# Two-layer modulated transformer with three token mixers and Strassen feed-forward blocks

A Trainium2 kernel in Tile, and a series of changes to it. Each change is traced through the code, then its result is given.

`build` walks two layers, each a feed-forward block, a mixer of three attention branches and a second feed-forward block, over feature-major tiles of 512 tokens. Weights arrive by DMA in `raw` tiles and are split into `hi` and `lo` F32R parts on ScalarE and VectorE (GpSimd where `pool` is set), and `mm3` multiplies them by split activations with three matmuls into a PSUM bank. For the blocks in `STRASSEN`, `ff_sevens` forms seven products per pair of tiles; `topup`, `casts` and `subs` move the weights through eight raw buffers. A clock in Python (`tick`, `at`, `fillq`) sets the order in which instructions are written, and Tile adds the semaphores and gives the slots of each tag.

## The inputs

The reference program's inputs, by name, type and shape:

~~~text
x: float32 [1, 256, 1024]
c: float32 [1, 1024]
ctx: float32 [1, 256, 1024]
c_ctx: float32 [1024]
ada_w: float32 [2, 1024, 9216]
ada_b: float32 [2, 9216]
norm_gain: float32 [2, 3, 1024]
ffn1_w1: float32 [2, 1024, 2816]
ffn1_w3: float32 [2, 1024, 2816]
ffn1_w2: float32 [2, 2816, 1024]
ffn2_w1: float32 [2, 1024, 2816]
ffn2_w3: float32 [2, 1024, 2816]
ffn2_w2: float32 [2, 2816, 1024]
w_in: float32 [2, 1024, 6816]
mla_q_norm: float32 [2, 384]
mla_w_qb: float32 [2, 384, 768]
mla_kv_norm: float32 [2, 256]
mla_w_kvb: float32 [2, 256, 1024]
diff_lambda: float32 [2, 4, 64]
diff_norm: float32 [2, 128]
ret_decay: float32 [2, 2, 4]
ret_norm: float32 [2, 128]
w_branch: float32 [2, 3, 512, 1024]
w_out: float32 [2, 1024, 1024]
final_norm: float32 [1024]
~~~

## The kernel

This version passes the check below. Parts that the changes do not touch are left out, as marked.

~~~python
import heapq
import math
from collections import deque
from contextlib import ExitStack, nullcontext
import numpy as np
import concourse.bacc as bacc
import concourse.bass as bass
import concourse.tile as tile
from concourse import bass_utils, mybir
F32 = mybir.dt.float32
F32R = mybir.dt.float32r
BF16 = mybir.dt.bfloat16
AF = mybir.ActivationFunctionType
ALU = mybir.AluOpType
AX = mybir.AxisListType
ET = mybir.EngineType
D = 1024
KD = 8
SEQ = 256
CTX = 256
T = SEQ + CTX
DEPTH = 2
DFF = 2816
NFF = DFF // 128
FF_GROUPS = ((0, 8), (8, 15), (15, 22))
NMOD = 9
EPS = 1e-6
STRASSEN = ((1, 0),)
ST_GROUPS = ((0, 6), (6, 12), (12, 16), (16, 22))
GRID_W = 64
ROPE_BASE = 10000.0
RET_ORDER = [*range(0, 16), *range(32, 48), *range(16, 32), *range(48, 64)]
BW = 512
MLA_SCALE = 96 ** -0.5
GAP_DIFF = (1200, 1500)
GAP_RET = 6000
GAP_MLA = 2600
SLACK_DIFF = 2500
SLACK_MLA = 1500
LAG = (1500, 3000)
WARMTH = (5, 6, 7)
STEP = 700
WARM = 8
PIECE = 256
HOLD = 4
EST = 1.2
DEEP = (2, 2, 2)
AT = (1, 3)
KEEP = (2, 1, 1, 4, 2, 4, 2)
HOOK = (2.2, 0.9)
ALL = slice(0, 128)
HX = slice(0, SEQ)
HC = slice(SEQ, T)
SM_GAIN = 0
SM_ADAB = 24
SM_QN = SM_ADAB + 72
SM_KVN = SM_QN + 3
SM_DN = SM_KVN + 2
SM_RN = SM_DN + 1
SM_DEC = SM_RN + 1
SM_LAM = SM_DEC + 8
SM_FIN = SM_LAM + 256
SM_W = SM_FIN + 8
FM_DIFF_Q, FM_DIFF_K, FM_RET_Q, FM_RET_K, FM_RET_G, FM_P0, FM_P1, FM_GATE = 0, 4, 8, 10, 12, 16, 19, 21
N_FM = 45
CB_ID = 0
CB_SEL = 128
CB_DC, CB_DS, CB_RC, CB_RS, CB_MC, CB_MS = (136 + 256 * i for i in range(6))
CB_POS = 136 + 256 * 6
CB_W = CB_POS + 8
class Builder:
    TAGS = {"sq": ("a", 2, T), "mod": ("a", 2, T), "silu": ("b", 2, T), "th": ("b", 2, T), "on": ("b", 2, T),
# ... lines 73 to 76 left out
    def __init__(self, ctx, tc, a):
        self.tc, self.nc, self.a = tc, tc.nc, a
        mk = lambda name, bufs, **kw: ctx.enter_context(tc.tile_pool(name=name, bufs=bufs, **kw))
# ... lines 80 to 93 left out
        self.events = []
        self.seq = 0
        self.busy = False
        self.fillq = deque()
        self.adaq = iter(())
        self.owed = 0.0
    def tick(self, ns):
        self.clock["pe"] += ns
        if self.busy:
            return
        while self.events and self.events[0][0] <= self.clock["pe"]:
            self.fire()
    def fire(self):
        t, _, fn = heapq.heappop(self.events)
        self.clock["pe"] = max(self.clock["pe"], t)
        self.busy = True
        fn()
        self.busy = False
    def at(self, t, fn):
        heapq.heappush(self.events, (max(t, self.clock["pe"]), self.seq, fn))
        self.seq += 1
    def est(self, eng, ns, after):
        self.clock[eng] = max(self.clock[eng], after) + ns * EST + 60
        return self.clock[eng]
    def fill_step(self):
        while self.fillq:
            if next(self.fillq[0], self) is self:
                self.fillq.popleft()
            else:
                return True
        return False
    def advance(self):
        if self.events and self.events[0][0] <= self.clock["pe"]:
            self.fire()
        elif not self.fill_step():
            if not self.events:
                return False
            self.fire()
        return True
    def until(self, cond):
        while not cond():
            if not self.advance():
                raise RuntimeError("nothing left to do")
    def until_t(self, t):
        while self.clock["pe"] < t:
            if not (self.events and self.events[0][0] <= t) and not self.fillq:
                self.clock["pe"] = t
                return
            self.advance()
    def drain(self, fills=False):
        while self.events or (fills and self.fillq):
            self.advance()
    def gap(self, ns):
        t = self.clock["pe"] + ns
        while self.clock["pe"] < t and self.fill_step():
            pass
    def pair(self, name, dt=F32R, pool=None):
        return (pool or self.qkv).tile([128, 2, T], dt, tag="pair", name=name)
    def mm_bank(self):
        return self.ps_mm.tile([128, T], F32, tag="mm", name="mm")
    def s_bank(self):
        return self.ps_s.tile([128, T], F32, tag="s", name="s")
    def t_bank(self):
        return self.ps_t.tile([128, T], F32, tag="t", name="t")
    def o_bank(self):
        return self.ps_o.tile([128, T], F32, tag="o", name="o")
    def tmp(self, name, dt=F32):
        tag, bufs, w = self.TAGS[name]
        return self.tp.tile([128, w * (2 if dt == BF16 else 1)], dt, tag=tag, name=name, bufs=bufs)
    def small(self, w, tag, bufs=3):
        return self.sp.tile([128, w], F32, tag=tag, name=tag, bufs=bufs)
    def unit(self, src, n=1024, big=False, pool=False):
        nc = self.nc
        raw = self.rawp.tile([128, 1024], F32, tag="raw", name="raw")
        nc.sync.dma_start(raw[:, :n], src)
        if big:
            hi, lo = (self.qkv.tile([128, 1024], F32R, tag="pair", name="wx") for _ in range(2))
        else:
            hi, lo = (self.wp.tile([128, 1024], F32R, tag=g, name=g) for g in ("whi", "wlo"))
        eng = nc.gpsimd if pool else nc.vector
        step = PIECE if n == 1024 else n
        for o in range(0, n, step):
            c = slice(o, o + step)
            nc.scalar.copy(hi[:, c], raw[:, c])
            eng.tensor_tensor(out=lo[:, c], in0=raw[:, c], in1=hi[:, c].bitcast(F32), op=ALU.subtract)
        return hi, lo
    def mm(self, out, lhsT, rhs, start=True, stop=True, **kw):
        self.nc.tensor.matmul(out, lhsT=lhsT, rhs=rhs, start=start, stop=stop, **kw)
        return max(214.0, out.shape[-1] * 1.67)
    def mm3(self, out, sh, sl, mh, ml, start, stop, **kw):
        nc = self.nc
        nc.tensor.matmul(out, lhsT=sl, rhs=mh, start=start, stop=False, **kw)
        nc.tensor.matmul(out, lhsT=sh, rhs=ml, start=False, stop=False, **kw)
        nc.tensor.matmul(out, lhsT=sh, rhs=mh, start=False, stop=stop, **kw)
        return 3 * max(107.0, out.shape[-1] * 0.422)
    def gemm(self, out, w, acts, cols, m=128, off=0):
        hi, lo = w
        nk = len(acts)
        c = 0.0
        for k, p in enumerate(acts):
            ws = slice(off + k * m, off + (k + 1) * m)
            c += self.mm3(out[:, cols], hi[:, ws], lo[:, ws], p[:, 0, cols], p[:, 1, cols], k == 0, k == nk - 1)
            if k % 2 == 1 or k == nk - 1:
                self.tick(c)
                c = 0.0
                yield
    def run(self, g):
        for _ in g:
            pass
    def consts(self):
        nc, a, cp = self.nc, self.a, self.cp
        cb = cp.tile([128, CB_W], F32, name="cb")
        self.cb = cb
        self.ident = cb[:, CB_ID:CB_ID + 128]
        self.ones = cp.tile([128, 128], F32, name="ones")
        nc.vector.memset(self.ones, 1.0)
        nc.scalar.activation(self.small(1, "lut", 1), self.ones[:, 0:1], AF.Silu)
        self.ct = cp.tile([128, KD, 2], F32, name="ct")
        nc.scalar.dma_start(self.ct, a["ct"])
        self.sm = [cp.tile([128, SM_W], F32, name=f"sm{l}") for l in range(DEPTH)]
        self.neghalf = cp.tile([128, 4], F32, name="neghalf")
        nc.gpsimd.memset(self.neghalf, -0.5)
        self.mods = [cp.tile([128, 2, NMOD, KD], F32, name=f"mods{l}") for l in range(DEPTH)]
        self.gs = [cp.tile([128, 2, 3, KD], F32, name=f"gs{l}") for l in range(DEPTH)]
    def load_x(self):
        self.xT = []
        for k in range(KD):
            t = self.xp.tile([128, T], F32, tag="x", name="x")
            self.nc.sync.dma_start(t, self.a["xc"][k])
            self.xT.append(t)
        self.nc.sync.dma_start(self.cb[:, 0:CB_DC], self.a["consts"][:, 0:CB_DC])
        self.nc.sync.dma_start(self.sm[0], self.a["smalls"][0])
    def late_consts(self):
        nc, a = self.nc, self.a
        nc.sync.dma_start(self.cb[:, CB_DC:], a["consts"][:, CB_DC:])
        for l in range(1, DEPTH):
            nc.sync.dma_start(self.sm[l], a["smalls"][l])
    def cond(self, queue):
        nc = self.nc
        out = []
        for s in range(2):
            t = self.qkv.tile([128, 1024], F32, tag="pair", name="cond")
            queue.dma_start(t, self.a["cvec"][s].to_broadcast([128, 1024]))
            nc.scalar.activation(t, t, AF.Silu)
            out.append(t)
        return out
    def ada_dot(self, l, m, k, raw, cond, streams):
        junk = self.tmp("junk", BF16)
        for s in streams:
            self.nc.vector.scalar_tensor_tensor(out=junk, in0=raw, scalar=1.0, in1=cond[s], op0=ALU.mult, op1=ALU.mult,
                                                accum_out=self.mods[l][:, s, m, k:k + 1])
    def ada(self, l, mods, cond):
        nc, a = self.nc, self.a
        M, sm = self.mods[l], self.sm[l]
        self.araw = [self.qkv.tile([128, 1024], F32, tag="pair", name="araw") for _ in range(2)]
        for m in mods:
            ns = (0,) if l == DEPTH - 1 and m > 4 else (0, 1)
            for k in range(KD):
                raw = self.araw[k % 2]
                nc.sync.dma_start(raw, a["ada"][l, m, k])
                self.ada_dot(l, m, k, raw, cond, ns)
                if k < KD - 1:
                    yield len(ns)
            for s in ns:
                d = M[:, s, m, :]
                nc.vector.tensor_tensor(out=d, in0=d, in1=sm[:, SM_ADAB + m * KD:SM_ADAB + (m + 1) * KD], op=ALU.add)
                if m in (1, 4, 7):
                    j = m // 3
                    nc.vector.scalar_tensor_tensor(out=self.gs[l][:, s, j, :], in0=d, scalar=1.0,
                                                   in1=sm[:, SM_GAIN + j * KD:SM_GAIN + (j + 1) * KD],
                                                   op0=ALU.add, op1=ALU.mult)
                elif m in (2, 5, 8):
                    nc.vector.tensor_scalar_mul(d, d, 0.5)
            yield len(ns)
    def hook(self, n):
        self.owed += 2 * n
        while self.owed > 0:
            d = next(self.adaq, None)
            if d is None:
                self.owed = 0.0
                return
            self.owed -= d
    def sumsq(self, acc, chunk, cols, first, tail=None):
        nc = self.nc
        if tail is not None:
            nc.scalar.activation(tail[:, cols], chunk[:, cols], AF.Square)
        elif first:
            nc.scalar.activation(acc[:, cols], chunk[:, cols], AF.Square)
        else:
            sq = self.tmp("sq")
            nc.scalar.activation(sq[:, cols], chunk[:, cols], AF.Square)
            nc.vector.tensor_tensor(out=acc[:, cols], in0=acc[:, cols], in1=sq[:, cols], op=ALU.add)
    def rstd(self, sums, n, scale, tag):
        nc = self.nc
        ms = self.small(4, "ms")
        nc.vector.tensor_scalar(out=ms[:, :n], in0=sums, scalar1=scale, scalar2=EPS, op0=ALU.mult, op1=ALU.add)
        r = self.small(4, tag)
        nc.gpsimd.tensor_tensor(out=r[:, :n], in0=ms[:, :n], in1=self.neghalf[:, :n], op=ALU.pow)
        return r
    def spread(self, R, r, n):
        c = 0.0
        for b in range(n):
            c += self.mm(R[:, b * 128:(b + 1) * 128], r[:, b:b + 1].to_broadcast([128, 128]), self.ident)
        return c
    def norm_chain(self, acc, nfeat, cols, apply, lag=1300, tail=None, warm=None):
        nc = self.nc
        n = (cols.stop - cols.start) // 128
        def busy(i):
            if warm:
                o = self.o_bank()
                for _ in range(warm[i]):
                    self.mm(o[:, 0:128], self.ones, self.ident)
        def sums():
            st = self.t_bank()
            c = 0.0
            part = lambda src, b, *f: self.mm(st[:, b:b + 1], src[:, cols.start + b * 128:cols.start + (b + 1) * 128],
                                              self.ones[:, 0:1], *f, skip_group_check=True)
            for b in range(n):
                c += part(acc, b, b == 0, tail is None)
            if tail is not None:
                busy(0)
                for b in range(n):
                    c += part(tail, b, False, True)
            busy(1)
            self.tick(c)
            r = self.rstd(st[:, :n], n, 1.0 / nfeat, "rstd")
            self.at(self.clock["pe"] + 1600, lambda: bcast(r))
        def bcast(r):
            R = self.t_bank()
            self.tick(self.spread(R, r, n))
            busy(2)
            apply(R)
        self.at(self.clock["pe"] + lag, sums)
    def modulate(self, out, chunk, R, gs, sh, cols, keep=None):
        nc = self.nc
        n = cols.stop - cols.start
        t = self.tmp("mod") if keep is None else keep
        nc.vector.scalar_tensor_tensor(out=t[:, :n], in0=chunk[:, cols], scalar=gs, in1=R[:, :n],
                                       op0=ALU.mult, op1=ALU.mult)
        hi, lo = out[:, 0, cols], out[:, 1, cols]
        if sh is None:
            nc.scalar.copy(hi, t[:, :n])
            nc.vector.tensor_tensor(out=lo, in0=t[:, :n], in1=hi.bitcast(F32), op=ALU.subtract)
        else:
            self.last_act = nc.scalar.activation(hi, t[:, :n], AF.Identity, bias=sh).ins
            nc.vector.scalar_tensor_tensor(out=lo, in0=t[:, :n], scalar=sh, in1=hi.bitcast(F32),
                                           op0=ALU.add, op1=ALU.subtract)
    def split(self, out, src, cols):
        nc = self.nc
        hi, lo = out[:, 0, cols], out[:, 1, cols]
        nc.scalar.copy(hi, src[:, cols])
        nc.vector.tensor_tensor(out=lo, in0=src[:, cols], in1=hi.bitcast(F32), op=ALU.subtract)
    def start_norm(self, l, j, acc, s, cols, tail, stash=False):
        if s == 0:
            self.hn = [self.pair("h", pool=self.hp) for _ in range(KD)]
            self.hready = [0, 0]
            self.stash = [self.pair("stash", F32) for _ in range(KD // 2)] if stash else None
        def apply(R):
            def one(k):
                self.modulate(self.hn[k], self.xT[k], R, self.gs[l][:, s, j, k:k + 1],
                              self.mods[l][:, s, 3 * j, k:k + 1], cols,
                              self.stash[k // 2][:, k % 2, cols] if stash else None)
                self.hready[s] = k + 1
                if k + 1 < KD:
                    self.at(self.clock["pe"] + STEP, lambda: one(k + 1))
            one(0)
        self.norm_chain(acc, D, cols, apply, LAG[s], tail, WARMTH if (l, j) == (DEPTH - 1, 2) else None)
    def out_phase(self, getw, acts, l, gm, halves, acc, after, pre, each=None, begin=0):
        nc = self.nc
        cols = slice(halves[0][1].start, halves[-1][1].stop)
        ns = 3 if len(halves) == 2 and after else 0
        tail = self.tmp("tail") if acc is not None else None
        def evac(c, ps, s, hc):
            nc.vector.scalar_tensor_tensor(out=self.xT[c][:, hc], in0=ps[:, hc], scalar=self.mods[l][:, s, gm, c:c + 1],
                                           in1=self.xT[c][:, hc], op0=ALU.mult, op1=ALU.add)
            if acc is not None:
                self.sumsq(acc, self.xT[c], hc, c == 0, tail if c == KD - 1 else None)
            if each is not None:
                each(c)
        nfirst = 2 if gm == 5 or len(halves) == 1 else begin
        ws = [getw(c) for c in range(nfirst)]
        pss = [self.mm_bank() for _ in ws]
        for k, p in enumerate(acts if nfirst else ()):
            kw = slice(k * 128, (k + 1) * 128)
            for (hi, lo), ps in zip(ws, pss):
                self.tick(self.mm3(ps[:, cols], hi[:, kw], lo[:, kw], p[:, 0, cols], p[:, 1, cols], k == 0, k == len(acts) - 1))
        for c in range(KD - ns):
            if c < nfirst:
                ps = pss[c]
            else:
                w = getw(c)
                ps = self.mm_bank()
                self.run(self.gemm(ps, w, acts, cols))
            for s, hc in halves:
                evac(c, ps, s, hc)
            if gm != 5 and after is None:
                self.hook(HOOK[1])
            if c == 2 and pre is not None:
                pre(0)
        if ns:
            last = range(KD - ns, KD)
            ws = [getw(c) for c in last]
            pre(1)
            banks = [self.mm_bank() for _ in last]
            for s, hc in halves:
                for w, ps, c in zip(ws, banks, last):
                    self.run(self.gemm(ps, w, acts, hc))
                    evac(c, ps, s, hc)
                after(s, hc, tail)
        elif after:
            pre(1)
            for s, hc in halves:
                after(s, hc, tail)
    def first_units(self, srcs):
        got = []
        def pre(i):
            if i == 0:
                got.extend(self.unit(x, big=True) for x in srcs[:2])
            else:
                got.extend(self.unit(x) for x in srcs[2:])
        return got, pre
# ... lines 415 to 423 left out
    def ff_units(self, l, i):
        return [self.a["w13"][l, i, f, j] for f in range(2) for j in range(2)]
    def token_forms(self, l, j):
        nc = self.nc
        M = self.mods[l]
        X, C = M[:, 0, 3 * j, :], M[:, 1, 3 * j, :]
# ... lines 430 to 435 left out
        def cut(out, q, cols, sign):
            src = self.stash[q][:, :, cols]
            hi, lo = (out[:, i, :].rearrange("p (k t) -> p k t", k=2) for i in range(2))
            nc.scalar.activation(hi, src, AF.Copy, scale=sign)
            add(out=lo, in0=src, scalar=sign, in1=hi.bitcast(F32), op0=ALU.mult, op1=ALU.subtract)
        for q in range(2):
# ... lines 442 to 451 left out
            cut(n2[q], q, HX, 1.0)
        def third():
            for q in range(2):
                cut(n3[q], q, HC, 1.0)
        def fourth():
            for k in range(4):
                add(out=at(k, HX), in0=at(k, HX), scalar=X[:, k + 4:k + 5], in1=at(k + 4, HX),
                    op0=ALU.add, op1=ALU.add)
            for q in range(2):
                cut(n4[q], q, HX, -1.0)
# ... lines 462 to 464 left out
        return {"b11": plain(0, HX), "b21": plain(4, HX), "b22": plain(4, HC), "n1": plain(0, HC),
                "n2": form(n2), "n3": form(n3), "n4": form(n4)}, third, fourth
    def product(self, out, w, acts, start, stop):
        hi, lo = w
        for j in range(2):
            o = out[:, j * SEQ:(j + 1) * SEQ]
            c = 0.0
            for k, (mh, ml) in enumerate(acts):
                ws = slice(j * 512 + k * 128, j * 512 + (k + 1) * 128)
                c += self.mm3(o, hi[:, ws], lo[:, ws], mh, ml, start and j + k == 0, k == 3, skip_group_check=True)
            self.clock["pe"] += c
    def ff_sevens(self, l, i, banks, halves, gm):
        nc, a, j = self.nc, self.a, STRASSEN.index((l, i))
        W = a["w13p"][j]
        npair = NFF // 2
        add = nc.vector.tensor_tensor
        neg = nc.vector.scalar_tensor_tensor
        width = lambda gi: 128 * (ST_GROUPS[gi][1] - ST_GROUPS[gi][0])
        steps, loads = [], []
        after = {f1 // 2 - 1: gi for gi, (f0, f1) in enumerate(ST_GROUPS[:-1])}
        steps.append((1, "p1"))
        for p in range(1, npair):
            steps += [(p, k) for k in ("p2", "p6", "p5", "p7")]
            if p + 1 < npair:
                steps.append((p + 1, "p1"))
            steps += [(p, "p4"), (p, "p3")]
            if p in after:
                steps += [(after[p], c) for c in range(KD)]
        need = {"p1": "r0", "p2": "r1", "p6": "n", "p7": "s3", "p4": "r3"}
        for p, k in steps:
            if not isinstance(k, str):
                src = a["w2m"][j, k] if p == len(ST_GROUPS) - 2 else a["w2s"][j, p, k]
                loads.append(((p, k), src, None, width(p)))
            elif k in need:
                b = {"r0": (0, None), "r1": (1, None), "n": (2, 3), "s3": (0, 2), "r3": (3, None)}[need[k]]
                loads.append(((p, need[k]), W[p, b[0]], None if b[1] is None else W[p, b[1]], 1024))
        loads = deque(loads)
        free = deque(self.rawp.tile([128, 1024], F32, tag="raw", name="raw") for _ in range(4))
        extra = 4
        raws, forms, used = {}, {}, {-1, -2}
        state = {"nf": 0, "pre": -1, "extra": 4}
        def topup():
            while loads:
                if not free:
                    if not state["extra"]:
                        return
                    state["extra"] -= 1
                    free.append(self.qkv.tile([128, 1024], F32, tag="pair", name="raw"))
                key, src, plus, n = loads.popleft()
                raws[key] = b = free.popleft()
                nc.sync.dma_start(b[:, :n], src)
                if plus is not None:
                    nc.gpsimd.dma_start(b[:, :n], plus, accum_op=ALU.add)
        def release(key):
            free.append(raws.pop(key))
        def preadd(f):
            if f >= len(steps) or state["pre"] >= f:
                return
            state["pre"] = f
            p, k = steps[f]
            if k == "p6":
                add(out=raws[p, "r0"], in0=raws[p, "r0"], in1=raws[p, "n"], op=ALU.add)
            elif k == "p3":
                add(out=raws[p, "r1"], in0=raws[p, "r1"], in1=raws[p, "r0"], op=ALU.add)
                release((p, "r0"))
        def casts(most=4):
            new = []
            while len(used) < most and state["nf"] < len(steps):
# ... lines 533 to 536 left out
                state["nf"] += 1
                p, k = steps[f]
                preadd(f)
                key = (p, {"p1": "r0", "p2": "r1", "p6": "r0", "p5": "n", "p7": "s3", "p4": "r3", "p3": "r1"}.get(k, k))
                n = 1024 if isinstance(k, str) else width(p)
                hi, lo = (self.wp.tile([128, 1024], F32R, tag=g, name=g) for g in ("whi", "wlo"))
                nc.scalar.copy(hi[:, :n], raws[key][:, :n])
                forms[f] = hi, lo
                used.add(f)
                new.append((f, key, n))
            return new
        def subs(new):
            for f, key, n in new:
                hi, lo = forms[f]
                add(out=lo[:, :n], in0=raws[key][:, :n], in1=hi[:, :n].bitcast(F32), op=ALU.subtract)
                if steps[f][1] not in ("p1", "p2", "p6"):
                    release(key)
            preadd(state["nf"])
            topup()
        pend = [None]
        t = {}
        gts = []
        groups = [None] * len(ST_GROUPS)
        outs = {}
        topup()
        subs(casts())
        B, third, fourth = self.token_forms(l, 2 * i)
        used.clear()
        used.update((0, 1))
        gg = []
        for b in range(2):
            u = self.tmp("silu")
            nc.scalar.activation(u, banks[2 * b], AF.Silu)
            gg.append(self.tmp("gg"))
            add(out=gg[b], in0=u, in1=banks[2 * b + 1], op=ALU.mult)
            subs(casts(3 + b))
        gts += [self.pair("g") for _ in gg]
        def first_tiles():
            for g, v in zip(gts, gg):
                self.split(g, v, slice(0, T))
        between = {0: third, 1: fourth, 5: first_tiles}
        for f, (p, k) in enumerate(steps):
            act0 = dve0 = gate = None
            done = [f]
            w = forms.pop(f)
            if k == "p1":
                t[p] = d = {"q1": self.mm_bank()}
                self.product(d["q1"], w, B["b11"], True, False)
                d["s1"] = self.tmp("s1")
                act0 = lambda: nc.scalar.copy(d["s1"], d["q1"])
            elif k == "p2":
                d = t[p]
                d["g"] = [self.pair("g") for _ in range(2)]
                gts += d["g"]
                q = self.s_bank()
                self.product(q, w, B["b21"], True, True)
                dve0 = lambda: add(out=d["s1"], in0=d["s1"], in1=q, op=ALU.add)
                gate = d["s1"], d["g"][0], HX, False
            elif k == "p6":
                d = t[p]
                self.product(d["q1"], w, B["n2"], False, False)
# ... lines 598 to 637 left out
                def evac(c):
                    for s, hc in halves:
                        neg(out=self.xT[c][:, hc], in0=outs[c][:, hc], scalar=self.mods[l][:, s, gm, c:c + 1],
                            in1=self.xT[c][:, hc], op0=ALU.mult, op1=ALU.add)
# ... lines 642 to 661 left out
            if gate:
                u, v = gate[0][:, 0:SEQ], gate[0][:, SEQ:T]
                hi, lo = gate[1][:, 0, gate[2]], gate[1][:, 1, gate[2]]
                silu = lambda: nc.scalar.activation(u, u, AF.Silu)
                mul = lambda: add(out=u, in0=u, in1=v, op=ALU.mult)
            if gate and gate[3]:
                silu()
            new = casts()
            if gate and not gate[3]:
                silu()
            if gate and gate[3]:
                mul()
            subs(new)
            if gate and not gate[3]:
                mul()
            if gate:
                nc.scalar.copy(hi, u)
                pend[0] = lambda lo=lo, u=u, hi=hi: add(out=lo, in0=u, in1=hi.bitcast(F32), op=ALU.subtract)
            if f in between:
                between[f]()
        if pend[0]:
            pend[0]()
        return gts
    def gated(self, f, gt, cols):
        nc = self.nc
        u, v = f[:, 0:SEQ], f[:, SEQ:T]
        nc.scalar.activation(u, u, AF.Silu)
        nc.vector.tensor_tensor(out=u, in0=u, in1=v, op=ALU.mult)
        hi, lo = gt[:, 0, cols], gt[:, 1, cols]
        nc.scalar.copy(hi, u)
        nc.vector.tensor_tensor(out=lo, in0=u, in1=hi.bitcast(F32), op=ALU.subtract)
    def ffn(self, l, i, halves, first, acc, after, pre, begun=None, each=None):
        nc, a = self.nc, self.a
        cols = slice(halves[0][1].start, halves[-1][1].stop)
        gm = 2 if i == 0 else 8
        start = []
        if begun is None:
            banks = [self.mm_bank(), self.s_bank(), self.mm_bank(), self.s_bank()]
            for s, hc in halves:
                h = self.hn
                for k in range(KD):
# ... lines 703 to 738 left out
    def startup(self):
# ... lines 740 to 748 left out
        nc.gpsimd.memset(wz, 1.0)
        def busy(n, w=128):
            for _ in range(n):
                self.mm(banks[0][:, 0:w], self.ones, wz[:, 0:w])
# ... lines 753 to 761 left out
        R = self.t_bank()
        self.hn = h = [self.pair("h", pool=self.hp) for _ in range(KD)]
        raws = {}
        def load(k):
            raw = [self.qkv.tile([128, 4, 256], F32, tag="pair", name="raw1") for _ in range(2)]
            for i in range(2):
                nc.sync.dma_start(raw[i], a["ada0"][k, i])
            raws[k] = raw, self.unit(a["wst"][k], 768, pool=True)
# ... lines 770 to 817 left out
    def ret_tables(self, l):
        nc = self.nc
        sm = self.sm[l]
        lg = self.sp.tile([128, 8], F32, tag="lg", name="lg", bufs=1)
        nc.scalar.activation(lg, sm[:, SM_DEC:SM_DEC + 8], AF.Exp)
        nc.vector.tensor_scalar_mul(lg, lg, -1.0)
        dec = self.sp.tile([128, 4, 4, 2], F32, tag="dec", name="dec", bufs=1)
# ... lines 825 to 833 left out
    def ret_masks(self):
        nc, a = self.nc, self.a
        M = [self.pair("mask", F32) for _ in range(2)]
        rf, rb = (self.rawp.tile([128, 1024], F32, tag="raw", name="rel") for _ in range(2))
# ... lines 838 to 877 left out
    def fm_proj(self, l, u, h, ncols):
        w = self.unit(self.a["win"][l, u])
        ps = self.mm_bank()
        yield from self.gemm(ps, w, h, slice(0, ncols))
        return ps
    def v_proj(self, l, j, h, halves, first=None):
        nc = self.nc
        out = [self.pair("v", F32) for _ in range(2)]
# ... lines 886 to 912 left out
    def diff_proj(self, l, h, nq):
        self.dqk = []
        for hd in range(4):
            qk = self.pair("dqk", F32)
            for i, (base, n) in enumerate(((FM_DIFF_Q, nq), (FM_DIFF_K, T))):
                ps = yield from self.fm_proj(l, base + hd, h, n)
                self.rope(qk[:, i, :], ps, ALL, 16, CB_DC, CB_DS, n)
            self.dqk.append(qk)
    def ret_proj(self, l, h, nq):
        nc = self.nc
        self.rqk, self.rg = [], []
        self.kctx = self.tmp("kctx")
        def kctx(qk, c):
            def go():
                tk = self.t_bank()
                for b in range(2):
                    nc.tensor.transpose(tk[:, b * 128:(b + 1) * 128], qk[:, 1, SEQ + b * 128:SEQ + (b + 1) * 128],
                                        self.ident)
                self.tick(214)
                kv = self.kctx.rearrange("p (b f) -> p b f", b=2)[:, :, c * 128:(c + 1) * 128]
                nc.scalar.copy(kv, tk[:, 0:256].rearrange("p (b f) -> p b f", b=2))
            return go
        for c in range(2):
            qk = self.pair("rqk", F32)
            for i, (base, n) in enumerate(((FM_RET_Q, nq), (FM_RET_K, T))):
                ps = yield from self.fm_proj(l, base + c, h, n)
                self.rope(qk[:, i, :], ps, ALL, 16, CB_RC, CB_RS, n)
                if i:
                    self.at(self.clock["pe"] + 1200, kctx(qk, c))
            self.rqk.append(qk)
        for c in range(2):
            g = self.pair("rg", F32)
            for i in range(2):
# ... lines 946 to 948 left out
                nc.vector.scalar_tensor_tensor(out=g[:, i, :nq], in0=th[:, :nq], scalar=1.0, in1=ps[:, :nq],
                                               op0=ALU.add, op1=ALU.mult)
            self.rg.append(g)
    def score_banks(self, w):
        if w == SEQ:
            b = self.s_bank()
            return [b[:, 0:SEQ], b[:, SEQ:T]], b
        return [self.s_bank(), self.s_bank()], None
    def score_wait(self, w, slack):
        n = 1 if w == SEQ else 2
        self.until_t(max(self.sfree[:n]) - slack)
        self.sfree = self.sfree[n:]
    def softmax(self, S, both, w, P, s):
        nc = self.nc
        nm = self.small(2, "nm", 4)
# ... lines 964 to 976 left out
    def transp(self, P, nk, eng):
# ... lines 978 to 990 left out
        return sb, t
    def back(self, src, nqb):
        nc = self.nc
        yt = self.t_bank()
        for b in range(nqb):
            nc.tensor.transpose(yt[:, b * 128:(b + 1) * 128], src[:, b * 128:(b + 1) * 128], self.ident)
        self.tick(nqb * 118)
        return yt
    def row_norm(self, on, ss, nqb):
        nc = self.nc
        r = self.rstd(ss[:, :nqb], nqb, 1.0 / 128, "rr4")
        o3 = on[:, :nqb * 128].rearrange("p (q f) -> p q f", f=128)
        nc.vector.tensor_tensor(out=o3, in0=o3,
                                in1=r[:, :nqb].rearrange("p (q f) -> p q f", f=1).to_broadcast([128, nqb, 128]),
                                op=ALU.mult)
    def diff_attn(self, l, nqb, gap):
# ... lines 1007 to 1014 left out
        def prep(hd):
# ... lines 1016 to 1018 left out
            ks = [self.xp.tile([128, T], F32R, tag="x", name="ks") for _ in range(4)]
# ... lines 1020 to 1030 left out
        def unit(hd, qb, st):
# ... lines 1032 to 1035 left out
            S = [self.s_bank()[:, :w] for _ in range(2)]
            P = [self.tmp("P"), self.tmp("P")]
# ... lines 1038 to 1052 left out
            def tr():
                pt, t = self.transp(P[0], nk, 0)
                left[0] -= 1
                self.at(t, lambda: pv(pt))
# ... lines 1057 to 1104 left out
    def ret_attn(self, l, nqb, gap):
# ... lines 1106 to 1109 left out
        def unit(hd):
# ... lines 1111 to 1115 left out
            A = []
# ... lines 1117 to 1122 left out
            for st in range(nqb // 2):
                t0 = st * SEQ
                S = self.s_bank()
# ... lines 1126 to 1193 left out
    def mla_norm(self, l, h, j, base, n, nch, gcol):
# ... lines 1195 to 1197 left out
        for i in range(nch):
# ... lines 1199 to 1204 left out
            raws.append(z)
        def apply(R):
            pn = [self.pair("pn") for _ in raws]
            for i, z in enumerate(raws):
                self.modulate(pn[i], z, R, sm[:, gcol + i:gcol + i + 1], None, slice(0, n))
            self.pn[j] = pn
        self.norm_chain(acc, 128 * nch, slice(0, n), apply, 2500)
    def mla_p1(self, l, h, nq):
        yield from self.mla_norm(l, h, 0, FM_P1, T, 2, SM_KVN)
    def mla_p0(self, l, h, nq):
        yield from self.mla_norm(l, h, 1, FM_P0, nq, 3, SM_QN)
        w = self.unit(self.a["wkr"][l], 768)
        ps = self.mm_bank()
        yield from self.gemm(ps[0:96, :], w, h, slice(0, T), m=96)
        self.krope = kr = self.tmp("krope")
        self.rope(kr, ps, slice(64, 96), 8, CB_MC, CB_MS, T)
# ... lines 1221 to 1237 left out
    def mla_rope(self, l, nq):
        self.qrope = self.pair("qrope", F32)
        for c in range(2):
            w = self.unit(self.a["wqr"][l, c], 384)
            ps = self.mm_bank()
            yield from self.gemm(ps, w, self.pn[1], slice(0, nq))
            self.rope(self.qrope[:, c, :], ps, ALL, 8, CB_MC, CB_MS, nq, MLA_SCALE)
# ... lines 1245 to 1262 left out
        def done():
            self.mqk[pr] = qk
        self.at(self.clock["pe"] + 2500, done)
    def mla_attn(self, l, h, nq, nqb, gap):
# ... lines 1267 to 1270 left out
        def unit(pr, qb, st):
# ... lines 1272 to 1276 left out
            P = [self.tmp("P"), self.tmp("P")]
# ... lines 1278 to 1291 left out
            def tr():
                pts = []
                for i in range(2):
                    pt, t = self.transp(P[i], nk, 1 - i)
                    pts.append(pt)
                left[0] -= 1
                self.at(t, lambda: pv(pts))
# ... lines 1299 to 1336 left out
    def gate(self, l, u, h, nq, out):
        w = self.unit(self.a["win"][l, FM_GATE + u])
        pg = self.mm_bank()
        yield from self.gemm(pg, w, h, slice(0, nq))
        self.nc.scalar.activation(out, pg[:, 0:nq], AF.Tanh, scale=0.5)
    def gates(self, l, br, h, nq, cs):
        for c in cs:
            if c % 2 == 0:
                self.th.append(self.pair("gate", F32))
            yield from self.gate(l, br * KD + c, h, nq, self.th[c // 2][:, c % 2, 0:nq])
    def merge(self, l, br, y, h, nq, first):
# ... lines 1348 to 1354 left out
        for c in range(KD):
# ... lines 1356 to 1364 left out
            if first:
                self.acc[c] = self.xp.tile([128, T], F32, tag="x", name="acc")
# ... lines 1367 to 1377 left out
    def mixer(self, l, nq, first, spill, acc, after, pre):
        nc, a = self.nc, self.a
        nqb = nq // 128
        halves = ((0, HX), (1, HC))
        self.dv = self.v_proj(l, 0, None, halves, first)
        h = self.hn
        for k in range(KD):
            nc.gpsimd.dma_start(spill[k][:, 0:nq], self.xT[k][:, 0:nq])
        with self.tc.issue_after(self.last_act):
            self.lam(l, 0.8 - 0.6 * math.exp(-0.3 * l))
        self.run(self.diff_proj(l, h, nq))
        self.rv = self.v_proj(l, 1, h, ((None, slice(0, T)),))
        self.drain()
        with self.tc.issue_after(self.last_act):
            self.ret_tables(l)
        self.pn = [None, None]
        self.fillq.append(self.ret_proj(l, h, nq))
        self.fillq.append(self.mla_p1(l, h, nq))
        ydiff = self.diff_attn(l, nqb, GAP_DIFF[l])
        self.fillq.append(self.merge(l, 1, ydiff, h, nq, True))
        self.until(lambda: len(self.fillq) <= 1)
        self.drain()
        yret = self.ret_attn(l, nqb, GAP_RET)
        self.fillq.append(self.merge(l, 2, yret, h, nq, False))
        self.run(self.mla_p0(l, h, nq))
        self.until(lambda: self.pn[1] is not None)
        self.until(lambda: len(self.fillq) <= 1)
        self.mla_v(l)
        self.run(self.mla_rope(l, nq))
        self.mqk = {}
        self.run(self.mla_heads(l, nq, 0))
        self.drain(True)
        self.th = []
        ymla = self.mla_attn(l, h, nq, nqb, GAP_MLA)
        self.drain(True)
        self.run(self.merge(l, 0, ymla, None, nq, False))
        self.xT = []
        for k in range(KD):
            t = self.xp.tile([128, T], F32, tag="x", name="x")
            nc.gpsimd.dma_start(t[:, 0:nq], spill[k][:, 0:nq])
            self.xT.append(t)
        self.out_phase(lambda c: self.unit(a["wout"][l, c]), self.hacc, l, 5, halves if nq == T else halves[:1],
                       acc, after, pre)
# ... lines 1421 to 1427 left out
        def go(ot=self.ot):
            for b in range(2):
                nc.tensor.transpose(ot[b][:, (c % 4) * 128:(c % 4 + 1) * 128], xg[:, b * 128:(b + 1) * 128], self.ident)
            self.tick(236)
        self.at(self.clock["pe"] + (3400 if c < KD - 1 else 1200), go)
    def finish(self, acc, tail):
# ... lines 1434 to 1441 left out
        for b in range(2):
            o = self.qkv.tile([128, D], F32, tag="pair", name="fin")
# ... lines 1444 to 1447 left out
    def build(self):
        nc, a = self.nc, self.a
        both = ((0, HX), (1, HC))
        self.consts()
        self.load_x()
        begun = self.startup()
        self.late_consts()
        spills = [self.dp.tile([KD, 128, T], F32, name=f"spill{l}", tag=f"spill{l}", bufs=1) for l in range(DEPTH)]
        first = None
        for l in range(DEPTH):
            last = l == DEPTH - 1
            halves = both[:1] if last else both
            acc = self.tmp("acc")
            nxt, pre = self.first_units([a["wv"][l, 0, u] for u in range(4)])
            self.ffn(l, 0, both, first, acc, lambda *v: self.start_norm(l, 1, acc, *v), pre, begun)
            begun = None
            self.run(self.adaq)
            acc2 = self.tmp("acc")
            first, pre = self.first_units(self.ff_units(l, 1))
            self.mixer(l, SEQ if last else T, nxt, spills[l], acc2,
                       lambda *v: self.start_norm(l, 2, acc2, *v), pre)
            if not last:
                self.adaq = self.ada(l + 1, range(NMOD), self.cond(nc.scalar))
            acc = self.tmp("acc")
            nxt, pre = (None, None) if last else self.first_units(self.ff_units(l + 1, 0))
            if last:
                self.ffn(l, 1, halves, first, acc, lambda s, hc, tail: self.finish(acc, tail), lambda i: None,
                         each=self.turn_out)
            else:
                self.ffn(l, 1, halves, first, acc, lambda *v: self.start_norm(l + 1, 0, acc, *v, stash=True), pre)
                first = nxt
def _consts():
# ... lines 1480 to 1486 left out
    def table(d, pos):
        inv = (f(ROPE_BASE) ** (-np.arange(0, d, 2, dtype=f) / f(d))).astype(f)
        ang = (pos.astype(f)[:, None] * inv[None, :]).astype(f)
        c, s = np.cos(ang).T, np.sin(ang).T
        return np.concatenate([c, c]), np.concatenate([-s, s])
# ... lines 1492 to 1516 left out
def _cols(w, n):
    k, m = w.shape[-2] // 128, w.shape[-1] // n
    lead = w.shape[:-2]
    w = w.reshape(lead + (k, 128, m, n))
    nl = len(lead)
    return np.ascontiguousarray(w.transpose(tuple(range(nl)) + (nl + 2, nl + 1, nl, nl + 3))).reshape(lead + (m, 128, k * n))
def _fm(v):
    return np.ascontiguousarray(np.swapaxes(v.reshape(v.shape[:-1] + (v.shape[-1] // 128, 128)), -1, -2))
def _layout(i):
    L = DEPTH
# ... lines 1527 to 1583 left out
def kernel(**inputs):
# ... lines 1585 to 1588 left out
    for n, v in g.items():
        v = np.ascontiguousarray(v)
        arrays[f"in_{n}"] = v
        a[n] = nc.dram_tensor(f"in_{n}", v.shape, mybir.dt.from_np(v.dtype), kind="ExternalInput").ap()
    a["out"] = nc.dram_tensor("out_0", (2, 128, D), F32, kind="ExternalOutput").ap()
# ... lines 1594 to 1601 left out
~~~

## The check

Each version is built for the chip and then run in the instruction-level simulator with its race detector on. The run must end, and the outputs must be finite and agree with the reference within bounds. A version can fail by a data race (a PSUM bank conflict among them), a semaphore race, a deadlock, NaN or inf, wrong values, a read of memory that it has not written, or a refusal by the build. The simulator fills memory that was never written with NaN and refuses most reads of bytes that still belong to an earlier tile. Tile gives a tile its slot at its first write; tiles of one tag take their slots in the order in which the code first writes them, while other ready work may be reordered; a deadlock over slots is found when the kernel is built.

## Change 1, to the kernel above

This one passes the check and is taken as given; later changes start from it.

~~~diff
--- before.py
+++ after.py
@@ -25,7 +25,8 @@
 FF_GROUPS = ((0, 8), (8, 15), (15, 22))
 NMOD = 9
 EPS = 1e-6
-STRASSEN = ((1, 0),)
+STRASSEN = ((0, 1), (1, 0))
+DOTS = {(0, 1): ((0, 1, 2), ()), (1, 0): ((3, 4), (5, 6, 7))}
 ST_GROUPS = ((0, 6), (6, 12), (12, 16), (16, 22))
 GRID_W = 64
 ROPE_BASE = 10000.0
@@ -97,6 +98,7 @@
         self.fillq = deque()
         self.adaq = iter(())
         self.owed = 0.0
+        self.second = {}
     def tick(self, ns):
         self.clock["pe"] += ns
         if self.busy:
@@ -242,9 +244,43 @@
         for s in streams:
             self.nc.vector.scalar_tensor_tensor(out=junk, in0=raw, scalar=1.0, in1=cond[s], op0=ALU.mult, op1=ALU.mult,
                                                 accum_out=self.mods[l][:, s, m, k:k + 1])
+    def cond_halves(self, queue):
+        out = []
+        for s in range(2):
+            ts = [self.tmp("P") for _ in range(2)]
+            for i, t in enumerate(ts):
+                queue.dma_start(t, self.a["cvec"][s, :, i * T:(i + 1) * T].to_broadcast([128, T]))
+                self.nc.scalar.activation(t, t, AF.Silu)
+            out.append(ts)
+        return out
+    def half_dots(self, l, m, k, raw, streams):
+        M, nc = self.mods[l], self.nc
+        if k == 0:
+            self.second[m] = self.small(2 * KD, "ah", 2)
+        for s in streams:
+            for i, o in ((0, M[:, s, m, k:k + 1]), (1, self.second[m][:, s * KD + k:s * KD + k + 1])):
+                junk = self.tmp("junk", BF16)
+                nc.vector.scalar_tensor_tensor(out=junk[:, :T], in0=raw[:, i * T:(i + 1) * T], scalar=1.0, in1=self.halves[s][i],
+                                               op0=ALU.mult, op1=ALU.mult, accum_out=o)
+        if k == KD - 1:
+            for s in streams:
+                d = M[:, s, m, :]
+                nc.vector.tensor_tensor(out=d, in0=d, in1=self.second[m][:, s * KD:(s + 1) * KD], op=ALU.add)
+            self.ada_end(l, m, streams)
+    def ada_end(self, l, m, ns):
+        nc, M, sm = self.nc, self.mods[l], self.sm[l]
+        for s in ns:
+            d = M[:, s, m, :]
+            nc.vector.tensor_tensor(out=d, in0=d, in1=sm[:, SM_ADAB + m * KD:SM_ADAB + (m + 1) * KD], op=ALU.add)
+            if m in (1, 4, 7):
+                j = m // 3
+                nc.vector.scalar_tensor_tensor(out=self.gs[l][:, s, j, :], in0=d, scalar=1.0,
+                                               in1=sm[:, SM_GAIN + j * KD:SM_GAIN + (j + 1) * KD],
+                                               op0=ALU.add, op1=ALU.mult)
+            elif m in (2, 5, 8):
+                nc.vector.tensor_scalar_mul(d, d, 0.5)
     def ada(self, l, mods, cond):
         nc, a = self.nc, self.a
-        M, sm = self.mods[l], self.sm[l]
         self.araw = [self.qkv.tile([128, 1024], F32, tag="pair", name="araw") for _ in range(2)]
         for m in mods:
             ns = (0,) if l == DEPTH - 1 and m > 4 else (0, 1)
@@ -254,16 +290,7 @@
                 self.ada_dot(l, m, k, raw, cond, ns)
                 if k < KD - 1:
                     yield len(ns)
-            for s in ns:
-                d = M[:, s, m, :]
-                nc.vector.tensor_tensor(out=d, in0=d, in1=sm[:, SM_ADAB + m * KD:SM_ADAB + (m + 1) * KD], op=ALU.add)
-                if m in (1, 4, 7):
-                    j = m // 3
-                    nc.vector.scalar_tensor_tensor(out=self.gs[l][:, s, j, :], in0=d, scalar=1.0,
-                                                   in1=sm[:, SM_GAIN + j * KD:SM_GAIN + (j + 1) * KD],
-                                                   op0=ALU.add, op1=ALU.mult)
-                elif m in (2, 5, 8):
-                    nc.vector.tensor_scalar_mul(d, d, 0.5)
+            self.ada_end(l, m, ns)
             yield len(ns)
     def hook(self, n):
         self.owed += 2 * n
@@ -498,7 +525,29 @@
             elif k in need:
                 b = {"r0": (0, None), "r1": (1, None), "n": (2, 3), "s3": (0, 2), "r3": (3, None)}[need[k]]
                 loads.append(((p, need[k]), W[p, b[0]], None if b[1] is None else W[p, b[1]], 1024))
+        plain = [deque(), deque()]
+        for m in DOTS[l, i][0]:
+            plain[0].extend((m, k, (0, 1)) for k in range(KD))
+        for m in DOTS[l, i][1]:
+            plain[1].extend((m, k, (0,)) for k in range(KD))
+        forms_at = [n for n, (p, k) in enumerate(steps) if not isinstance(k, str)]
+        pairs_at = [n for n, (p, k) in enumerate(steps) if k in ("p5", "p4", "p1") and p > 1]
+        where = {}
+        for at, q in ((forms_at, plain[0]), (pairs_at, plain[1])):
+            q = list(q)
+            for n, d in enumerate(q):
+                where[at[n * len(at) // len(q)]] = d
+        both, loads = loads, []
+        f = 0
+        for n, (p, k) in enumerate(steps):
+            if not isinstance(k, str) or k in need:
+                loads.append(both[f])
+                f += 1
+            if n in where:
+                loads.append((where[n], a["ada"][1, where[n][0], where[n][1]], None, 1024))
         loads = deque(loads)
+        waiting = deque(where[n] for n in sorted(where))
+        due = [0]
         free = deque(self.rawp.tile([128, 1024], F32, tag="raw", name="raw") for _ in range(4))
         extra = 4
         raws, forms, used = {}, {}, {-1, -2}
@@ -552,6 +601,12 @@
                 if steps[f][1] not in ("p1", "p2", "p6"):
                     release(key)
             preadd(state["nf"])
+            due[0] += sum(f in where for f, _, _ in new)
+            if due[0] and waiting[0] in raws:
+                due[0] -= 1
+                d = waiting.popleft()
+                self.half_dots(1, *d[:2], raws[d], d[2])
+                release(d)
             topup()
         pend = [None]
         t = {}
@@ -681,6 +736,11 @@
                 between[f]()
         if pend[0]:
             pend[0]()
+        while waiting:
+            d = waiting.popleft()
+            self.half_dots(1, *d[:2], raws[d], d[2])
+            release(d)
+            topup()
         return gts
     def gated(self, f, gt, cols):
         nc = self.nc
@@ -1465,9 +1525,11 @@
             acc2 = self.tmp("acc")
             first, pre = self.first_units(self.ff_units(l, 1))
             self.mixer(l, SEQ if last else T, nxt, spills[l], acc2,
-                       lambda *v: self.start_norm(l, 2, acc2, *v), pre)
-            if not last:
-                self.adaq = self.ada(l + 1, range(NMOD), self.cond(nc.scalar))
+                       lambda *v: self.start_norm(l, 2, acc2, *v, stash=not last), pre)
+            if last:
+                self.adaq = self.ada(l, (8,), self.cond(nc.scalar))
+            else:
+                self.halves = self.cond_halves(nc.scalar)
             acc = self.tmp("acc")
             nxt, pre = (None, None) if last else self.first_units(self.ff_units(l + 1, 0))
             if last:
~~~

## Change 2, on top of change 1

~~~diff
--- before.py
+++ after.py
@@ -98,7 +98,6 @@
         self.fillq = deque()
         self.adaq = iter(())
         self.owed = 0.0
-        self.second = {}
     def tick(self, ns):
         self.clock["pe"] += ns
         if self.busy:
@@ -256,16 +255,16 @@
     def half_dots(self, l, m, k, raw, streams):
         M, nc = self.mods[l], self.nc
         if k == 0:
-            self.second[m] = self.small(2 * KD, "ah", 2)
+            self.second = self.small(2 * KD, "ah", 2)
         for s in streams:
-            for i, o in ((0, M[:, s, m, k:k + 1]), (1, self.second[m][:, s * KD + k:s * KD + k + 1])):
+            for i, o in ((0, M[:, s, m, k:k + 1]), (1, self.second[:, s * KD + k:s * KD + k + 1])):
                 junk = self.tmp("junk", BF16)
                 nc.vector.scalar_tensor_tensor(out=junk[:, :T], in0=raw[:, i * T:(i + 1) * T], scalar=1.0, in1=self.halves[s][i],
                                                op0=ALU.mult, op1=ALU.mult, accum_out=o)
         if k == KD - 1:
             for s in streams:
                 d = M[:, s, m, :]
-                nc.vector.tensor_tensor(out=d, in0=d, in1=self.second[m][:, s * KD:(s + 1) * KD], op=ALU.add)
+                nc.vector.tensor_tensor(out=d, in0=d, in1=self.second[:, s * KD:(s + 1) * KD], op=ALU.add)
             self.ada_end(l, m, streams)
     def ada_end(self, l, m, ns):
         nc, M, sm = self.nc, self.mods[l], self.sm[l]
@@ -531,7 +530,7 @@
         for m in DOTS[l, i][1]:
             plain[1].extend((m, k, (0,)) for k in range(KD))
         forms_at = [n for n, (p, k) in enumerate(steps) if not isinstance(k, str)]
-        pairs_at = [n for n, (p, k) in enumerate(steps) if k in ("p5", "p4", "p1") and p > 1]
+        pairs_at = [n for n, (p, k) in enumerate(steps) if k in ("p5", "p4") and p > 1]
         where = {}
         for at, q in ((forms_at, plain[0]), (pairs_at, plain[1])):
             q = list(q)
~~~

The change keeps the tile of the second-half dot sums in one attribute, `self.second`, instead of a dictionary entry per `m`, and drops the `p1` steps from `pairs_at`. Two things are to be checked: whether every entry of `plain[1]` keeps a step of its own in `where`, and whether `self.second` is the tile of the current `m` at each `half_dots` call.

`DOTS[1, 0]` puts `m` = 5, 6 and 7 into `plain[1]`, eight `k` each, so 24 entries. `pairs_at` now holds `p5` and `p4` for `p` = 2 to 10, which is 18 steps. Entry `n` goes to index `n * 18 // 24`: entries 0 and 1 share index 0, entries 4 and 5 share index 3, and so on. `where[at[n * len(at) // len(q)]] = d` keeps the later one. Six entries vanish from `loads` and `waiting`: `k` = 0 and `k` = 4 of each `m`.

For `m` = 5 the dots write columns 1, 2, 3, 5, 6 and 7 of `M[:, 0, 5, :]`. At `(4, "p4")`, with `k` = 7, the add with `in0=d` reads all eight columns of `mods[1]`, and columns 0 and 4 were never written.

`self.second` is wrong as well: `m` = 3 replaces it between `k` = 2 and `k` = 3 of `m` = 5. At that add, however, its columns 0 to 5 come from `m` = 3, with 3 and 5 rewritten, and 6 and 7 from `m` = 5. That fault yields wrong sums; the read of `mods[1]` is what stops the run.

Verdict: it reads memory that it has not written, or goes out of bounds.

Result: the version read memory that it had not written, or went out of bounds.

~~~text
RuntimeError: Attempt to read data for sbuf tensor mods1_107 (id: 14) accessed memory that's partially uninitialized
~~~

## Change 3, on top of change 1

~~~diff
--- before.py
+++ after.py
@@ -629,7 +629,7 @@
         def first_tiles():
             for g, v in zip(gts, gg):
                 self.split(g, v, slice(0, T))
-        between = {0: third, 1: fourth, 5: first_tiles}
+        between = {0: third, 1: fourth, 2: first_tiles}
         for f, (p, k) in enumerate(steps):
             act0 = dve0 = gate = None
             done = [f]
@@ -736,11 +736,6 @@
                 between[f]()
         if pend[0]:
             pend[0]()
-        while waiting:
-            d = waiting.popleft()
-            self.half_dots(1, *d[:2], raws[d], d[2])
-            release(d)
-            topup()
         return gts
     def gated(self, f, gt, cols):
         nc = self.nc
~~~

The change runs `first_tiles` after step 2 instead of step 5 and deletes the loop at the end of `ff_sevens` that worked off what was left in `waiting`. Two things are to be checked: whether the `pair` tiles that `first_tiles` writes get slots at step 2, and whether the calls of `subs` have emptied `waiting` by the last step.

`first_tiles` writes `gts[0]` and `gts[1]`, two `pair` tiles, from `gg`, which is complete before the loop. `fourth`, which cuts the last form out of `stash`, runs at step 1. The `pair` tiles in use at step 2 include the four that `topup` took as raw buffers and pair 1's first `g`, kept for the `w2` steps after pair 2. These still live at step 5, so waiting three steps frees none of them; `stash` has had its last read at step 1, and the forms in `B` are read again by every later pair. The slots that serve the two tiles at step 5 in the version it starts from are free at step 2 too.

The steps in `where` are distinct: 24 of 24 form steps for `(0, 1)`; 16 of 24 and 24 of 27 for `(1, 0)`. A dot is loaded right behind its step's weights. When it falls due, `r0`, `r1`, the next `r0`, the step's own buffer and the dot fill at most five of eight buffers. `subs` serves one per step. For `(0, 1)`, 20 steps follow the last dot's step. For `(1, 0)` it is `(10, "p5")`, cast before `forms.pop(f)` takes it, so the calls from `(10, "p6")` to `(10, "p3")` can serve it. `waiting` ends empty.

Verdict: it passes the check.

Result: the version passed the check.

## Change 4, on top of change 1

~~~diff
--- before.py
+++ after.py
@@ -333,22 +333,17 @@
         def sums():
             st = self.t_bank()
             c = 0.0
-            part = lambda src, b, *f: self.mm(st[:, b:b + 1], src[:, cols.start + b * 128:cols.start + (b + 1) * 128],
-                                              self.ones[:, 0:1], *f, skip_group_check=True)
             for b in range(n):
-                c += part(acc, b, b == 0, tail is None)
-            if tail is not None:
-                busy(0)
-                for b in range(n):
-                    c += part(tail, b, False, True)
-            busy(1)
+                o = cols.start + b * 128
+                c += self.mm(st[:, b:b + 1], acc[:, o:o + 128], self.ones[:, 0:1], True, tail is None)
+                if tail is not None:
+                    c += self.mm(st[:, b:b + 1], tail[:, o:o + 128], self.ones[:, 0:1], False, True)
             self.tick(c)
             r = self.rstd(st[:, :n], n, 1.0 / nfeat, "rstd")
             self.at(self.clock["pe"] + 1600, lambda: bcast(r))
         def bcast(r):
             R = self.t_bank()
             self.tick(self.spread(R, r, n))
-            busy(2)
             apply(R)
         self.at(self.clock["pe"] + lag, sums)
     def modulate(self, out, chunk, R, gs, sh, cols, keep=None):
~~~

In `norm_chain`, each column of `st` now gets its `acc` matmul with start set and then its `tail` matmul, `skip_group_check` is dropped, and all calls of `busy` go. Two things are to be checked: whether a finished column of `st` survives the next column's start matmul, and whether each `tail` matmul executes before that next start matmul and so adds to its `acc` sum.

Every column of `st` is one F32 value per partition in a single 2 KiB bank, and the 128 columns of the stationary operand make each matmul write all four quadrants. A start matmul for column `b + 1` therefore clears the written-bits of column `b` too. The Trainium skill's PSUM page states that only bits are cleared and the bytes keep their data. After its own matmuls column `b` is the output of no further matmul in `sums`; `rstd` reads `st[:, :n]` on VectorE, which takes the data whatever the bits say. The finished column survives.

Inside the loop the `tail` matmul of column `b` stands between the two starts. `tail` may be ready later than `acc`, but all these matmuls write one bank of one tile, and Tile serializes such accesses in code order. The skill's TensorE page adds that matmuls start and complete in program order. Thus `tail` finds the bit its `acc` matmul has just set and adds. Where `tail` is `None`, start and stop fall on the same matmul. The `busy` matmuls wrote `o` tiles that nobody read, so no value goes with them.

Verdict: it passes the check.

Result: the version passed the check.

## Change 5, on top of change 1

~~~diff
--- before.py
+++ after.py
@@ -98,7 +98,6 @@
         self.fillq = deque()
         self.adaq = iter(())
         self.owed = 0.0
-        self.second = {}
     def tick(self, ns):
         self.clock["pe"] += ns
         if self.busy:
@@ -256,16 +255,16 @@
     def half_dots(self, l, m, k, raw, streams):
         M, nc = self.mods[l], self.nc
         if k == 0:
-            self.second[m] = self.small(2 * KD, "ah", 2)
+            self.second = self.small(2 * KD, "ah", 2)
         for s in streams:
-            for i, o in ((0, M[:, s, m, k:k + 1]), (1, self.second[m][:, s * KD + k:s * KD + k + 1])):
+            for i, o in ((0, M[:, s, m, k:k + 1]), (1, self.second[:, s * KD + k:s * KD + k + 1])):
                 junk = self.tmp("junk", BF16)
                 nc.vector.scalar_tensor_tensor(out=junk[:, :T], in0=raw[:, i * T:(i + 1) * T], scalar=1.0, in1=self.halves[s][i],
                                                op0=ALU.mult, op1=ALU.mult, accum_out=o)
         if k == KD - 1:
             for s in streams:
                 d = M[:, s, m, :]
-                nc.vector.tensor_tensor(out=d, in0=d, in1=self.second[m][:, s * KD:(s + 1) * KD], op=ALU.add)
+                nc.vector.tensor_tensor(out=d, in0=d, in1=self.second[:, s * KD:(s + 1) * KD], op=ALU.add)
             self.ada_end(l, m, streams)
     def ada_end(self, l, m, ns):
         nc, M, sm = self.nc, self.mods[l], self.sm[l]
~~~

The change replaces the dictionary `self.second`, which held one tile per `m`, by a single attribute that `half_dots` sets anew whenever `k` is 0. Two things are to be checked: whether all dots of one `m` run before another `m` reaches `k` = 0, and whether the two `ah` slots suffice for the tiles that are live at once.

`waiting` follows the sorted steps of `where`, and for `(1, 0)` these mix two queues: `m` = 5, 6, 7 on `pairs_at` at `n * 27 // 24`, `m` = 3, 4 on `forms_at` at `n * 24 // 16`. The order is `m` = 5 with `k` 0 to 3, then, after pair 2, `m` = 3 with `k` 0 to 5, then `m` = 5 with `k` 4 to 7, `m` = 6 with `k` 0 to 3, and after pair 5 `m` = 3 with `k` 6 and 7.

At `k` = 0 `m` = 3 replaces the tile of `m` = 5, whose closing add then reads eight written columns, four of them from `m` = 3. `m` = 6 sets a third tile and fills columns 0 to 3; `m` = 3 adds columns 6, 7, 14 and 15. Its closing add for `s` = 0 reads columns 0 to 7, and 4 and 5 were never written in this tile.

Two `ah` slots do suffice, since both older tiles have had their last access by then. But this is the sixth `ah` tile, three coming from `(0, 1)`, so its slot is reused and columns 4 and 5 still belong to an earlier tile. A chip would add stale sums.

Verdict: it reads memory that it has not written, or goes out of bounds.

Result: the version read memory that it had not written, or went out of bounds.

~~~text
RuntimeError: Attempt to read data for sbuf tensor ah_13865 (id: 1829) accessed memory that's potentially conflicting with
  - ah_10250 (line 165, 
~~~
